# A change to a kernel

A Trainium2 kernel in raw Bass. Each change is traced through the code before it is run; then its result is given, and at the end why.

## The inputs

From the reference program:

~~~python
D_MODEL = 1024
BATCH = 1
SEQ = 128
DEPTH = 2
DEC_BATCH = 1
DEC_SEQ = 512
PAST_LEN = 128
GRID_W = 64
CHUNK = 128
N_MIXERS = 2
N_A = (DEPTH + 1) // 2
N_B = DEPTH // 2
A_HEADS = 4
A_DV = D_MODEL // A_HEADS
A_DK = A_DV // 2
A_IN = 2 * A_HEADS * A_DK + 2 * A_HEADS * A_DV + 4 * A_HEADS
A_FBIAS_LO = 3.0
A_FBIAS_HI = 6.0
B_HEADS = 8
B_DK = D_MODEL // B_HEADS
B_DV = 2 * D_MODEL // B_HEADS
B_IN = 2 * B_HEADS * B_DK + 2 * B_HEADS * B_DV
B_DECAY_BASE = 5.0
ROPE_BASE = 10000.0
D_FF = ((8 * D_MODEL // 3 + 127) // 128) * 128
CONV_W = 3
EPS = 1e-6
kernel_name = 'hybrid_mlstm_retention_diffusion_step'
F32 = jnp.float32
_drawn_inputs = setup_inputs
def setup_inputs(seed: int = 0) -> dict:
    key = jax.random.key(seed)
    ks = jax.random.split(key, 32)
    nrm = lambda k, shape, s: jax.random.normal(k, shape, F32) * s
    f_bias = jnp.linspace(A_FBIAS_LO, A_FBIAS_HI, A_HEADS, dtype=F32)
    b_gate = nrm(ks[10], (N_A, 4, A_HEADS), 0.1)
    b_gate = b_gate.at[:, 1].add(f_bias).at[:, 3].add(f_bias)
    decay = B_DECAY_BASE + jnp.arange(B_HEADS, dtype=F32) + nrm(ks[14], (N_B, 2, B_HEADS), 0.1)
    return {
        'x_prompt': nrm(ks[0], (BATCH, SEQ, D_MODEL), 1.0),
        'x_sample': nrm(ks[1], (DEC_BATCH, DEC_SEQ, D_MODEL), 1.0),
        'state_mlstm_C': nrm(ks[2], (DEC_BATCH, N_A, 2, A_HEADS, A_DK, A_DV), 0.5),
        'state_mlstm_n': nrm(ks[3], (DEC_BATCH, N_A, 2, A_HEADS, A_DK), 0.5),
        'state_mlstm_m': nrm(ks[4], (DEC_BATCH, N_A, 2, A_HEADS), 1.0),
        'state_ret_S': nrm(ks[5], (DEC_BATCH, N_B, 2, B_HEADS, B_DK, B_DV), 1.0),
        'c': nrm(ks[6], (DEC_BATCH, D_MODEL), 1.0),
        'c_ctx': nrm(ks[7], (D_MODEL,), 1.0),
        'norm_gain': 1.0 + nrm(ks[8], (DEPTH, 4, D_MODEL), 0.02),
        'ada_w': nrm(ks[9], (DEPTH, D_MODEL, 6 * D_MODEL), 0.5 * D_MODEL ** -0.5),
        'ada_b': nrm(ks[11], (DEPTH, 6 * D_MODEL), 0.1),
        'ml_w_in': nrm(ks[12], (N_A, D_MODEL, A_IN), D_MODEL ** -0.5),
        'ml_b_gate': b_gate,
        'ml_norm': 1.0 + nrm(ks[13], (N_A, A_HEADS, A_DV), 0.02),
        'ml_w_out': nrm(ks[15], (N_A, A_HEADS * A_DV, D_MODEL), (A_HEADS * A_DV) ** -0.5),
        'ret_w_in': nrm(ks[16], (N_B, D_MODEL, B_IN), D_MODEL ** -0.5),
        'ret_decay': decay,
        'ret_norm': 1.0 + nrm(ks[17], (N_B, B_HEADS, B_DV), 0.02),
        'ret_w_out': nrm(ks[18], (N_B, B_HEADS * B_DV, D_MODEL), (B_HEADS * B_DV) ** -0.5),
        'ffn_w_up': nrm(ks[19], (DEPTH, D_MODEL, 2 * D_FF), D_MODEL ** -0.5),
        'ffn_conv': nrm(ks[20], (DEPTH, CONV_W, 2 * D_FF), 0.5),
        'ffn_conv_b': nrm(ks[21], (DEPTH, 2 * D_FF), 0.02),
        'ffn_w_down': nrm(ks[22], (DEPTH, D_FF, D_MODEL), D_FF ** -0.5),
    }
def setup_inputs(seed=0):
    import zlib
    import numpy as np
    out = dict(_drawn_inputs(seed))
    spreads = {}
    factors = {'ml_norm': 7.803, 'ret_norm': 8.0, 'ffn_conv_b': 4.188}
    for name, (base, spread) in spreads.items():
        noise = np.random.default_rng([zlib.crc32(name.encode()), seed]).standard_normal(out[name].shape)
        drawn = base * np.exp(spread * noise) if base else spread * noise
        out[name] = __import__('jax').numpy.asarray(drawn.astype(out[name].dtype))
    for name, factor in factors.items():
        out[name] = (out[name] * factor).astype(out[name].dtype)
    return out
~~~

## The kernel

This version passes the check below. Parts that the changes do not touch are left out, as marked.

~~~python
from contextlib import ExitStack, contextmanager
import math
import numpy as np
import concourse.bass as bass
from concourse import mybir
F32 = mybir.dt.float32
F32R = mybir.dt.float32r
ACT = mybir.ActivationFunctionType
ALU = mybir.AluOpType
ds = bass.ds
P = 128
D_MODEL = 1024
# ... lines 13 to 15 left out
TOK = PROMPT + SAMPLE
HALF = TOK // 2
CH = TOK // P
# ... lines 19 to 60 left out
def hybrid_step(nc, x_prompt, x_sample, st_C, st_n, st_m, st_S, c_lat, c_ctx, norm_gain, ada_w, ada_b,
# ... lines 62 to 64 left out
    with ExitStack() as ctx:
# ... lines 66 to 202 left out
        AT = ctx.enter_context(nc.psum_tensor("AT", [P, 4, 512], F32))
# ... lines 204 to 225 left out
        early_full, early_made = [sem("early_full0"), sem("early_full1")], [sem("early_made0"), sem("early_made1")]
# ... lines 227 to 244 left out
        hn_ready, ht_full, h_ready = sem("hn_ready"), sem("ht_full"), sem("h_ready")
# ... lines 246 to 259 left out
        GROUPS = [A_HEADS // 2, B_HEADS // 2]
# ... lines 261 to 654 left out
        def _(a):
# ... lines 656 to 801 left out
            for layer in range(DEPTH):
# ... lines 803 to 910 left out
                else:
                    scn_h, stg = Tally(), Tally()
                    scn_h.n, stg.n = A_HEADS, A_HEADS
                    def ret_group(g, last, after=None, led=False):
                        evac_qkv(after=after, led=led)
                        for hh in range(2):
# ... lines 917 to 928 left out
                            elif not last:
# ... lines 930 to 938 left out
                            if last and hh == 1:
# ... lines 940 to 944 left out
                            if not last:
# ... lines 946 to 1086 left out
        def _(v):
# ... lines 1088 to 1218 left out
            for layer in range(DEPTH):
# ... lines 1220 to 1302 left out
                def head_tail(tile, hh, col, gates, from_psum, split_next, turning=(), apart=1024):
# ... lines 1304 to 1320 left out
                    for vh in range(2):
                        ins = v.scalar_tensor_tensor(
                            hT[:, tile + vh, :] if isinstance(tile, int) else
                            hT[:, ds(tile + vh, 1), :].rearrange("p a t -> p (a t)"),
                            ATf[:, vh * apart:vh * apart + TOK],
# ... lines 1326 to 1384 left out
                                                            ALU.mult, ALU.add))
                                if n < 3:
                                    link(ins)
                            ins.then_inc(st_ready, 1)
                        if hh == 0:
                            low_unit(1)
                        elif h == A_HEADS - 1:
                            low_unit(3)
                        for c in range(CH):
                            b = 2 * (c % 2)
                            v.wait_ge(o_full, CH * h + c + 1)
                            den = AT[:, b:b + 2, DV]
                            link(v.scalar_tensor_tensor(dn[:, :], den, -1.0, eqcol[:, c, h:h + 33:32], ALU.mult, ALU.max))
                            link(v.tensor_tensor(dn[:, :], den, dn[:, :], ALU.max))
                            link(v.reciprocal(dn[:, :], dn[:, :]))
                            link(v.tensor_scalar(hn[:, c, :], AT[:, b, 0:DV], dn[:, 0:1], None, ALU.mult))
                            v.scalar_tensor_tensor(hn[:, c, :], AT[:, b + 1, 0:DV], dn[:, 1:2], hn[:, c, :],
                                                   ALU.mult, ALU.add).then_inc(o_free, 1)
                            v.wait_ge(o_free, CH * h + c + 1)
                            ins = v.bn_stats(stats[:, c, :], hn[:, c, :])
                        link(ins)
                        head_tail(2 * h, hh, norm_col + 2 * h, EVACS_BEFORE_ML + 7 * (h // 2) + 6 + hh, False,
                                  hh if h < A_HEADS - 2 else None, OUT0_ORDER[0:2] if h == A_HEADS - 1 else (),
                                  TOK if h == A_HEADS - 1 else 1024)
                else:
                    scnt, dcnt, ocnt, gcount, swn = (Tally() for _ in range(5))
                    scnt.n = A_HEADS
                    dcnt.n = 2 * A_HEADS
                    ocnt.n = CH * A_HEADS
                    gcount.n = EVACS_BEFORE_RET
                    sin_n, sout_n = Tally(), Tally()
                    sout_n.n = 64 * A_HEADS
                    def ret_group(g, last, first=False):
                        for s in (2, 3):
                            low_unit(s)
                        if first:
                            ret_tables()
                        v.wait_ge(swap_in, swn.add(64))
                        cos = rope[:, 0:SAMPLE].unsqueeze(1).to_broadcast([P, 4, SAMPLE])
                        sin = rope[:, SAMPLE:].unsqueeze(1).to_broadcast([P, 4, SAMPLE])
                        v.tensor_tensor(swapped[:, :, :], swapped[:, :, :], sin, ALU.mult)
                        link(v.tensor_tensor(qk[:, :, PROMPT:TOK], qk[:, :, PROMPT:TOK], cos, ALU.mult))
                        v.tensor_tensor(qk[:, :, PROMPT:TOK], qk[:, :, PROMPT:TOK], swapped[:, :, :],
                                        ALU.add).then_inc(rope_ready, 1)
                        low_unit(0)
                        for hh in range(2):
                            head = g * 2 + hh
                            hd.add()
                            if first and hh == 0:
                                ret_diagonal()
                            v.wait_ge(score_full, scnt.add())
                            v.tensor_tensor(Pm[:, :, :], chunks(0), Dm[:, ds(head, 1), :].to_broadcast([P, CH, P]),
                                            ALU.mult).then_inc(p_ready, 1)
                            v.wait_ge(ds_full, dcnt.add())
                            v.wait_ge(ret_state_in, sin_n.add(32))
                            v.wait_ge(state_out, sout_n.now())
                            sout_n.add(32)
                            for d in range(2):
                                ins = v.tensor_copy(Sout[:, d, :], ATf[:, d * 1024:d * 1024 + DV])
                            ins.then_inc(out_staged, 1)
                            for n in range(1, 4):
                                for d in range(2):
                                    at = d * 1024 + n * DV
                                    ins = v.scalar_tensor_tensor(Sst[:, d, n, :], Sst[:, d, n - 1, :],
                                                                 cdcol[:, d, ds(head, 1)],
                                                                 ATf[:, at:at + DV], ALU.mult, ALU.add)
                                if n < 3:
                                    link(ins)
                            ins.then_inc(st_ready, 1)
                            if hh == 0:
                                low_unit(1)
                            elif last:
                                for k in range(4):
                                    low_h(k)
                                low_unit(3)
                                for k in range(4, 8):
                                    low_h(k)
                            v.wait_ge(o_full, ocnt.add())
                            for c in range(CH):
                                ins = v.bn_stats(stats[:, c, :], ATf[:, c * DV:(c + 1) * DV])
# ... lines 1465 to 1471 stand in the diff
                              h1=(highs[1], 3)) as g:
                        ret_group(g + 1, False)
                    ret_group(GROUPS[1] - 1, True)
                    pjn.add(14 * GROUPS[1] - 2)
                    for s in range(SLOTS):
                        outs[s].add(GROUPS[1] * (4, 4, CH, 1)[s])
                if layer == 0:
                    for k in OUT0_ORDER[2:]:
                        low_h(k)
                    for u in range(2):
                        v.wait_ge(h_split[u], highs[u].add())
                        v.tensor_tensor(turn_low[u][:, :], turn[u][:, :], OUT0_HIGH[u].bitcast(F32), ALU.subtract
                                        ).then_inc(l_split[u], 1)
                    v.wait_ge(row_in, ROWS_IN[0])
                    for c in range(CH):
                        v.wait_ge(run_done, CH + c + 1)
                        post_of_bank(0, 0, c, FIRST_BANKS[0][c])
                    for s in range(2):
                        low_lead(s, w_high[s], w_low[s])
                    v.wait_ge(x_back, 16 * CH)
                    for kind, c in END_STEPS:
                        end_step(0, kind, c, FIRST_BANKS[1])
                        if (kind, c) == ("u", 2):
                            modulate(P_OUT)
                            pre_factor(1, 0)
                            v.tensor_copy(wait_here[:, :], eps[:, :]).then_inc(factor_ready, 1)
                else:
                    for k in range(10, 2 * B_HEADS):
                        low_h(k)
                    for u in range(OUT1_UNITS - 2):
                        if u == 3:
                            modulate(P_TURN)
                            v.wait_ge(row_out, 160)
                            pre_factor(1, 1)
                            post_factor(1, 1)
                            v.tensor_copy(wait_here[:, :], eps[:, :]).then_inc(factor_ready, 2)
                            v.wait_ge(row_in, ROWS_IN[1] + 64)
                            for c in range(CH):
                                v.wait_ge(run_done, RUNS_AT[2] + CH * u + c + 1)
                                post_of_bank(2, 0, c, OUT_BANKS[0][c])
                        low_out1(u + 2)
                        if u >= 4:
                            low_lead(u - 4, lead_high_ret[u - 4], w_low[u - 4])
                    v.wait_ge(x_back, 16 * (CH + 1))
                    v.wait_ge(row_in, ROWS_IN[2])
                    for kind, c in END_STEPS:
                        end_step(2, kind, c, OUT_BANKS[1])
                def taps(t, b, led=False, early=False):
                    if led:
                        src, done = AT[:, 2 * b:2 * b + 2, :], lead_taps
                    else:
                        s = pjn.n % 2
                        pjn.add()
                        src, done = PJ[:, s, :, :], pj_free[s]
                    cut = LEAD if led or early else HALF
                    v.wait_ge(conv_begun, cvn.add())
                    pieces = ((0, 0, 1, PROMPT), (0, PROMPT, (cut - PROMPT) // GRID_W, GRID_W),
                              (1, 0, (TOK - cut) // GRID_W, GRID_W))
                    for tap in (0, 2):
                        scalar = cols[:, ds(t + (COL_CONV + (layer * 3 + tap) * 2 * FT + b * FT), 1)]
                        for bank, lo, n, w in pieces:
                            z = src[:, bank, lo:lo + n * w].rearrange("p (r w) -> p r w", w=w)
                            o = conv[:, b, bank * cut + lo:bank * cut + lo + n * w].rearrange("p (r w) -> p r w", w=w)
                            o, z = (o[:, :, 1:w], z[:, :, 0:w - 1]) if tap == 0 else (o[:, :, 0:w - 1], z[:, :, 1:w])
                            ins = v.scalar_tensor_tensor(o, z, scalar, o, ALU.mult, ALU.add)
                        if tap == 0:
                            link(ins)
                    ins.then_inc(done, 1)
                    return (done, 2 * layer + b + 1) if led else (done, free[s].add())
                def up_pair(t, tile, slot, led=False, early=False, wide=UNIT):
                    taps(t, 0, led, early)
                    if early:
                        low_weights(slot)
                    v.wait_ge(*taps(t, 1, led, early))
                    v.wait_ge(gelu_ready, gen.add())
                    v.tensor_tensor(conv[:, 1, :], conv[:, 0, :], conv[:, 1, :], ALU.mult).then_inc(prod_ready, 1)
                    if not early:
                        low_weights(slot, wide)
                    v.wait_ge(acth_ready, gen.now())
                    at = ds(tile, 1)
# ... lines 1552 to 1606 left out
        def _(pe):
# ... lines 1608 to 1694 left out
            def chunk_run(high, low, of_high, of_low, k0, nk, c, bank, first, last):
                for k in range(nk):
                    at = slice(k * WIDE, (k + 1) * WIDE)
                    for n, (x, w) in enumerate(((of_high, high), (of_high, low), (of_low, high))):
                        ins = pe.matmul(bank, x[:, k0 + k, c * P:(c + 1) * P], w[:, at],
                                        start=(first and k == 0 and n == 0), stop=(last and k == nk - 1 and n == 2))
# ... lines 1701 to 1788 left out
            for layer in range(DEPTH):
# ... lines 1790 to 1819 left out
                def turn_in_gate():
# ... lines 1821 to 1823 left out
                    turn_back()
# ... lines 1825 to 1875 left out
                def turn_back(apart=1024):
                    pe.wait_ge(hn_ready, hnn.add())
                    for vh in range(2):
                        for c in range(CH):
                            at = vh * apart + c * P
                            ins = pe.transpose(ATf[:, at:at + P], hn[:, c, vh * P:(vh + 1) * P], ident)
                    ins.then_inc(ht_full, 1)
# ... lines 1883 to 1895 left out
                def out_unit(u, chunks_of, steps=()):
                    if 0 in chunks_of:
                        pe.wait_ge(l_split[u % 2], splits[u % 2].add())
                        pe.wait_ge(htl_ready, KT + u % 4 * 4 + 4)
                    for c in chunks_of:
                        if u == 4:
                            if c == 0:
                                pe.wait_ge(mod_ready, P_TURN + 1)
                            elif c >= 2:
                                pe.wait_ge(bank_read, READ_AT[2] + (3, 2, 4)[c - 2])
                                pe.wait_ge(y_squared, 20 + (3, 2, 4)[c - 2])
                        if u == 0 and c == 3:
                            pe.wait_ge(h_ready, A_HEADS + B_HEADS)
                        out_run(u, c).then_inc(run_done, 1)
                        for k in steps.get(c, ()) if steps else ():
                            early_step(TURN_N + k, P_TURN, k)
                        if u == 3 and c == 0:
                            ada_turn(P_TURN)
# ... lines 1914 to 1917 left out
                if layer == 0:
# ... lines 1919 to 1921 left out
                    for g in range(GROUPS[0]):
                        last = g == GROUPS[0] - 1
# ... lines 1924 to 1928 left out
                        for hh in range(2):
# ... lines 1930 to 1942 left out
                            in_pieces = not (hh == 1 and last)
# ... lines 1944 to 1959 left out
                                for n in range(4):
                                    c = n if d == 0 or n == 0 else CH - n
                                    ins = pe.matmul(AT[:, n, 0:DV + 1], kz[d][:, c, :], vt[:, c, hh, :], start=True, stop=True)
                                ins.then_inc(ds_full, 1)
                            if in_pieces:
                                project_piece(piece_slot, 1 - hh, range(6, KT))
                            else:
                                out_raw(2)
                            pe.wait_ge(st_ready, 2 * h + 2)
                            pe.wait_ge(qz_ready, 2 * h + 2)
                            for c in range(CH):
                                if c >= 2:
                                    pe.wait_ge(o_free, CH * h + c - 1)
                                for d in range(2):
                                    o = AT[:, 2 * (c % 2) + d, 0:DV + 1]
                                    ins = pe.matmul(o, W[:, d, c, :], vt[:, c, hh, :], start=True, stop=(c == 0))
                                    if c:
                                        ins = pe.matmul(o, qz[d][:, c - 1, :], Cst[:, d, c - 1 if d == 0 else CH - 1 - c, :],
                                                        start=False, stop=True)
                                ins.then_inc(o_full, 1)
                            if hh == 0:
                                turn_in_gate()
                            elif not last:
                                q_tile(1)
                            else:
                                out_raw(3)
                                pe.wait_ge(o_free, CH * A_HEADS - 1)
                                out_raw(4)
                            if hh == 1:
                                turn_back(TOK if last else 1024)
                else:
                    full[0].add()
                    full[1].add()
                    lead_tokens(1, lead_high_ml, ring_low, (0, P), 256)
                    hrn.n = scn.n = A_HEADS
                    stc.n, qzn.n = 2 * A_HEADS, 2 * A_HEADS
                    pe.wait_ge(ml_zero, 6)
                    def ret_group(last, led=False):
                        kv(None, led)
                        pe.wait_ge(rope_ready, ron.add())
                        for hh in range(2):
                            pe.wait_ge(h_ready, hrn.now())
                            hrn.add()
                            scores(hh)
                            gate_slot = None
                            if hh == 0:
                                gate(0)
                            elif not last:
                                gate(3)
                            else:
                                gate_slot = pj_slot()
                                project_piece(gate_slot, 1, range(0, 4), 1)
                            pe.wait_ge(p_ready, scn.add())
                            pe.wait_ge(kz_ready, scn.now())
                            for d in range(2):
                                for n in range(4):
                                    c = n if d == 0 or n == 0 else CH - n
                                    at = d * 1024 + n * DV
                                    ins = pe.matmul(ATf[:, at:at + DV], kz[d][:, c, :], vt[:, c, hh, 0:DV],
                                                    start=True, stop=True)
                            ins.then_inc(ds_full, 1)
                            if hh == 0:
                                gate(1)
                            elif not last:
                                q_tile(0)
                            else:
                                project_piece(gate_slot, 1, range(4, KT), 1)
                            pe.wait_ge(st_ready, stc.add())
                            pe.wait_ge(qz_ready, qzn.add(2))
                            for c in range(CH):
                                o = ATf[:, c * DV:(c + 1) * DV]
                                ins = pe.matmul(o, Pm[:, c, :], vt[:, c, hh, 0:DV], start=True, stop=(c == 0))
                                if c:
                                    for d in range(2):
                                        ins = pe.matmul(o, qz[d][:, c - 1, :], Sst[:, d, c - 1 if d == 0 else CH - 1 - c, :],
                                                        start=False, stop=(d == 1))
                            ins.then_inc(o_full, 1)
                            if hh == 0:
                                turn_in_gate()
                            elif not last:
# ... lines 2040 to 2048 stand in the diff
                              **per(2, 2, 1, 1)):
                        ret_group(False)
                    ret_group(True)
                if layer == 0:
                    pe.wait_ge(l_split[1], splits[1].add())
                    for half in range(2):
                        pe.wait_ge(htl_ready, 2 * half + 2)
                        for c in range(CH):
                            ins = chunk_run(w_high[1][:, half * 2 * WIDE:], ring_low[3][:, half * 2 * WIDE:], h_both[:, 0:KT, :],
                                            h_both[:, KT:, :], 4 + 2 * half, 2, c, FIRST_BANKS[0][c], False, half == 1)
                            if half == 1:
                                ins.then_inc(run_done, 1)
                    early_step(2 * KT, P_OUT, 0)
                    def run(i, c):
                        if c == 0:
                            pe.wait_ge(l_split[i], splits[i].add())
                            pe.wait_ge(htl_ready, KT)
                        if i == 0 and c != 1:
                            pe.wait_ge(bank_read, (1, 0, 3, 2, 4)[c])
                            pe.wait_ge(y_squared, (1, 0, 3, 2, 4)[c])
                        return chunk_run(OUT0_HIGH[i], turn_low[i], h_both[:, 0:KT, :], h_both[:, KT:, :], 4 * i, 4, c,
                                         FIRST_BANKS[1][c], i == 0, i == 1)
                    last_runs(0, run)
# ... lines 2072 to 2078 stand in the diff
                        out_unit(u, range(CH))
                    def run(i, c):
                        if c == 0:
                            pe.wait_ge(l_split[i], splits[i].add())
                        return out_run(6 + i, c)
                    last_runs(2, run)
                    lead_tokens(2, lead_high_ret, w_low, (0, KT * P), P)
                def down_run(part, n, c):
                    nh, k0, nk = LAST_UNITS[part][n]
                    return chunk_run(w_high[n % 2], w_low[n % 2], act_high, act_low, k0, nk, c, PART_BANKS[part][nh][c],
                                     n % 3 == 0, n % 3 == 2)
                def bank_free(part, nh, c):
                    read = READ_AT[2 * layer + 1]
                    if part == 0 and nh == 1:
                        if c == 0:
                            pe.wait_ge(pj_free[1], free[1].now())
                        elif c >= 2:
                            pe.wait_ge(bank_read, read + c - 1)
                    elif nh == 0:
                        if c == 0 and read + 10 * part > 0:
                            pe.wait_ge(bank_read, read + 10 * part)
                        elif c == CH - 1:
                            pe.wait_ge(pj_free[0], free[0].now())
                    elif c < 2:
                        pe.wait_ge(bank_read, read + 10 + 2 * c + 1)
                    elif c == 2:
                        pe.wait_ge(pj_free[1], free[1].now())
                def last_down(part):
                    assert pjn.n % 2 == 0
                    units = LAST_UNITS[part]
                    for n, (nh, k0, nk) in enumerate(units):
                        if part == 1 and n == 4:
                            break
                        pe.wait_ge(l_split[n % 2], splits[n % 2].add())
                        for c in range(CH):
                            if n % 3 == 0:
                                bank_free(part, nh, c)
                            if n < 3 and c == 0:
                                pe.wait_ge(act_ready, FT * layer + HALVES[0] * part + k0 + nk)
                            down_run(part, n, c).then_inc(run_done, 1)
                            if part == 0 and layer == 0:
                                for k in GAP_AT.get(CH * n + c, ()):
                                    if k == 0:
                                        pe.wait_ge(pj_free[0], free[0].now())
                                    early_step(GAP_N + k, P_GAP, k)
                                if n == 3 and c == 0:
                                    ada_turn(P_GAP)
                    if part == 0:
                        pe.wait_ge(bank_read, READ_AT[2 * layer + 1] + 7)
                        if layer == 0:
                            pe.wait_ge(mod_ready, P_GAP + 1)
                        return
                    def run(i, c):
                        if c == 0:
                            pe.wait_ge(l_split[i], splits[i].add())
                        return down_run(1, 4 + i, c)
                    last_runs(2 * layer + 1, run)
                for kind, turns, first in FFN:
                    out_per = 2 if kind == "up" else 1
                    def ffn_unit(j):
                        pe.wait_ge(l_split[j], splits[j].add())
                        for b in range(2):
                            s = pj_slot()
                            project_split(w_high[j], w_low[j], KT, b * KT * P, P, u_high, u_low, s).then_inc(made[j], 1)
                    if kind == "down":
                        last_down(int(first > 0))
                        continue
                    begun = int(first == 0)
                    with loop(pe, turns - begun, pjn=(pjn, 2 * out_per), f0=(free[0], out_per), f1=(free[1], out_per),
                              sp0=(splits[0], 1), sp1=(splits[1], 1)):
                        for j in range(2):
                            ffn_unit(j)
                for s in range(2):
                    full[s].add(FT + 2 * len(LAST_UNITS[0]))
_INS = ['x_prompt', 'x_sample', 'state_mlstm_C', 'state_mlstm_n', 'state_mlstm_m', 'state_ret_S', 'c', 'c_ctx',
        'norm_gain', 'ada_w', 'ada_b', 'ml_w_in', 'ml_b_gate', 'ml_norm', 'ml_w_out', 'ret_w_in', 'ret_decay',
        'ret_norm', 'ret_w_out', 'ffn_w_up', 'ffn_conv', 'ffn_conv_b', 'ffn_w_down']
_OUTS = [(1, PROMPT, D_MODEL), (1, SAMPLE, D_MODEL), (1, 1, 2, A_HEADS, DK, DV), (1, 1, 2, A_HEADS, DK),
         (1, 1, 2, A_HEADS), (1, 1, 2, B_HEADS, DK, DV)]
def shape_constants():
# ... lines 2159 to 2202 left out
~~~

## The check

Each version is built for the chip and then run in the instruction-level simulator with its race detector on. The run must end, and the outputs must be finite and agree with the reference within bounds. A version can fail by a data race, a semaphore race, a deadlock, NaN or inf, wrong values, a read of memory that it has not written, or a refusal by the build. The simulator fills memory that was never written with NaN and refuses most reads of bytes that still belong to an earlier tile.

## Change 1, to the kernel above

~~~diff
--- before.py
+++ after.py
@@ -1465,7 +1465,7 @@
                             link(ins)
                             gcount.add(6 if hh == 0 else 1)
                             head_tail(g * 4 + 2 * hh, hh, g * 4 + (norm_col + 2 * hh), gcount.now(), True,
-                                      (2 if hh == 0 else None) if last else hh, range(8, 10) if last and hh == 1 else ())
+                                      (2 if hh == 0 else None) if last else hh, range(8, 10) if last and hh == 1 else (), apart=TOK if last and hh == 1 else 1024)
                     ret_group(0, False, True)
                     with loop(v, GROUPS[1] - 2, own=(own, 9), hd=(hd, 2), sc=(scnt, 2), dc=(dcnt, 2), oc=(ocnt, 2),
                               gc=(gcount, 7), sw=(swn, 64), si=(sin_n, 64), so=(sout_n, 64), h0=(highs[0], 3),
@@ -2040,9 +2040,9 @@
                                 q_tile(1)
                             else:
                                 pe.wait_ge(pj_free[0], free[0].now())
-                                out_unit(0, range(2))
+                                out_unit(0, (0, 1, 4))
                             if hh == 1:
-                                turn_back()
+                                turn_back(TOK if last else 1024)
                     ret_group(False, True)
                     with loop(pe, GROUPS[1] - 2, pjn=(pjn, 14), f0=(free[0], 7), f1=(free[1], 7), h=(hrn, 2), sc=(scn, 2),
                               st=(stc, 2), qz=(qzn, 4), hn=(hnn, 2), ro=(ron, 1), sp0=(splits[0], 3), sp1=(splits[1], 3),
@@ -2072,7 +2072,7 @@
                     lead_tokens(0, w_high, w_low, (0, KT * P), P)
                 else:
                     pe.wait_ge(pj_free[1], free[1].now())
-                    out_unit(0, range(2, CH), {3: (0,), 4: (1,)})
+                    out_unit(0, (2, 3), {2: (0,), 3: (1,)})
                     out_unit(1, range(CH), {0: (2,), 2: (3,), 4: (4,)})
                     out_unit(2, range(CH), {0: (5,), 2: (6,), 4: (7,)})
                     for u in range(3, OUT1_UNITS - 2):
~~~

### Trace

1. Hunk 1 (Vector): the last head's `head_tail` gets `apart=TOK`, so its second read starts at ATf column 640, not 1024. Hunk 2 (PE): `out_unit(0, range(2))` becomes chunks 0, 1, 4, and the last `turn_back` uses TOK. Hunk 3 (PE): unit 0 finishes with chunks 2, 3, and early steps 0 and 1 move from after chunks 3, 4 to after chunks 2, 3. Touched: AT banks, `run_done`, `ht_full`, `h_ready`, the early-step bank.

2. Do both sides agree on `apart`? PE passes TOK when `last` and hh == 1; Vector uses `last and hh == 1`. The hh == 0 head goes through `turn_in_gate`, which calls `turn_back()` with 1024, and Vector keeps 1024. The keyword follows positional arguments and is declared. They match.

3. Layout with TOK = 640: vh 0 writes 0..639, vh 1 writes 640..1279. Starts for vh 1 are 640, 768, 896, 1024, 1152; no 128-wide transpose crosses a 512-column boundary. Banks 0, 1 and 2 are filled and bank 3 is untouched. The last mLSTM head reads the same way. Legal.

4. Is chunk 4 safe before `turn_back`? `OUT_BANKS` is left out. `PJ[:, s, :, :]` supplies four banks and AT four. Units 0 to 3 keep five chunks accumulating at once, so beside PJ at least one AT bank is used. The retention output `ATf[:, c * DV:(c + 1) * DV]` covers 0..1279, banks 0 to 2. The state products reach 2047, but Vector reads them before `st_ready`, on which PE waits. AT bank 3 is thus free before the transposes. If chunk 4 holds bank 3, neither the transposes nor the tail touches it, which fits the new layout.

5. Chunk 4's operands: `if 0 in chunks_of` still takes `l_split` and `htl_ready` at KT + 4 once, before chunk 0. Vector issues `low_h(k)` for k 0..3 before waiting for this `o_full`, so no cycle arises there. `steps=()` is guarded. Unit 0 raises `run_done` 3 + 2 = 5 times, as 2 + 3 did; the visible chunk-by-chunk reader starts at unit 3, whose order is unchanged.

6. Chunks 2 and 3 follow `pe.wait_ge(pj_free[1], free[1].now())`. Chunk 3 also takes `pe.wait_ge(h_ready, A_HEADS + B_HEADS)`, value 12, at the end of the last head's tail.

7. What did that wait cover for the early steps? Before: chunk 2, wait for 12, chunk 3, step 0, chunk 4, step 1. After: chunk 2, step 0, wait for 12, chunk 3, step 1. `early_step(TURN_N + k, P_TURN, k)` with k = 0 is now issued before the wait.

8. Where does step 0 write? The definition is left out. Its matmul result must be in PSUM, since PE has no other output. It cannot share the five banks of chunks 0 to 4, which stay open through unit 3. If those are four PJ banks and AT bank 3, what remains is AT banks 0, 1, 2. Unit 4 supports this: chunk 0 waits on `mod_ready`, as though taking over the turn's bank, while chunks 2 to 4 wait for reads of first-set chunks.

9. Those three banks hold the last transposes. Vector reads `ATf[:, vh * apart:vh * apart + TOK]`: vh 0 spans banks 0 and 1, vh 1 spans banks 1 and 2. Each of the three candidate banks is read by the tail, so no choice among them avoids the overlap.

10. Does another visible wait order the step after those reads? `htl_ready` at KT + 4 comes from `low_h` 0..3, before the tail. `pj_free[1]` concerns projection evacuation. `ht_full` goes PE to Vector, the opposite direction. `h_ready` comes one chunk too late. An early-weight semaphore inside the omitted helper could only help if raised after the tail; no printed line shows that. PE completion order keeps the step after the transposes, not after Vector's reads.

11. Consequence: PE may write a bank while Vector still reads it. The Trainium skill's PSUM page says a TensorE write and a VectorE read of one bank and quadrant at once is a collision, disjoint columns included; the hardware does not arbitrate. Step 1 remains after the wait.

12. The apart change, the chunk-4 move and the counters close on the printed lines, subject to the omitted bank table. The riskiest access is early step 0 ahead of the `h_ready` wait, and no printed line orders it. A PSUM race between that matmul and the last tail's reads is the forecast; the omitted helper leaves some doubt.

Verdict before the run: it fails with a data race (chance of passing: 30 in 100).

### Result

The version failed with a data race.

~~~text
PsumBankConflict: PSUM bank conflict (core 0): DVE READ(AT) and the earlier PE WRITE(AT) both use PSUM bank 5, partitions 0-31, and nothing orders them: the earlier instruction is PE instruction #7238 and engine DVE is only synchronized with PE instructions through #7225.
Prior Instruction I-10729 :  PE Matmult wait:S[early_full0]>=192 out=[dt.float32@AT_set+512:[[2048, 32], [1, 512]]] in=[dt.float32@turn0_set:[[2048, 128], [1, 512]], dt.float32@silu_c_set:[[46, 128], [1, 32]]] start_tensor_calc=True stop_tensor_calc=False tile_size=(128, 32) tile_position=(0, 0) 
Current Instruction I-4504 : DVE TensorScalarPtr wait:S[ht_full]>=12 out=[dt.float32@hT_set+8960:[[10240, 128], [1, 640]]] in=[dt.float32@AT_set:[[2048, 128], [1, 640]], dt.float32@cols_set+102:[[640, 128], [1, 1]], dt.float32@uT_set+3840:[[5120, 128], [1, 640]]] op0=AluOpType.mult reverse0=False op1=AluOpType.mult reverse1=False apply_transpose=False is_tensor_scalar_addr=False is_scalar_tensor_tensor=True is_tensor_tensor_scan=False negate_second_output=False 
~~~

## Trying a fix

Steps 7 to 11 found this. I-10729 is step 0 (`early_full0`, `turn0_set`), writing AT+512, bank 5; I-4504 is the tail's vh 0 read, columns 0..639. DVE's synchronization ends at PE #7225, before #7238. Step 0 must follow chunk 3's `h_ready` wait.

~~~diff
--- before.py
+++ after.py
@@ -2073,5 +2073,5 @@
                 else:
                     pe.wait_ge(pj_free[1], free[1].now())
-                    out_unit(0, (2, 3), {2: (0,), 3: (1,)})
+                    out_unit(0, (2, 3), {3: (0, 1)})
                     out_unit(1, range(CH), {0: (2,), 2: (3,), 4: (4,)})
                     out_unit(2, range(CH), {0: (5,), 2: (6,), 4: (7,)})
~~~

Both early steps now follow chunk 3, so PE passes `h_ready` 12 before either writes bank 5, as it did before the change. Step order, `run_done` counts, the hoisted chunk 4 and `apart=TOK` stay. Back-to-back steps use the same semaphores in the same order. The remaining risk is the left-out `OUT_BANKS`: chunk 4 likely holds AT bank 3, and another bank there would expose a second conflict. Chance of passing: 86 in 100.

The patched version passed the check.

The run confirms that early step 0 needs the `h_ready` wait in front of it; the patched version was not run on a chip. The patch cures the fault and gives up only step 0's place ahead of that wait; step 1 stays after chunk 3, and the hoisted chunk 4 and `apart=TOK` stay. That chunk 4 holds AT bank 3 rested on the left-out `OUT_BANKS`, and the run does not show which bank it has.

## Why change 1 failed

A write to a PSUM bank must come after a wait that covers the bank's last reader on another engine; the Trainium skill's PSUM page gives the rule per bank and quadrant. Before the change, step 0 hung on chunk 3, behind `if u == 0 and c == 3`. A chip could be harmed: such a collision is not arbitrated, and the matmul can also overwrite columns that the tail has not read.

The trace in hindsight. The forecast was right. Step 7 decided it by seeing that step 0 now precedes the `h_ready` wait; steps 9 and 10 completed it. Steps 4 and 8 rested on left-out lines: `OUT_BANKS` and `early_step` are not printed, so AT banks 0, 1 and 2 as the remaining candidates was inference. The message settles the choice for step 0 as AT bank 1. Step 6 took the twelfth `h_ready` increment to be "at the end of the last head's tail" without printed lines; the patched version, ordered by that wait, supports it. Step 10's doubt about a wait inside the helper is settled: the matmul waits on `early_full0`, and the checker found no ordering. The `apart` change and the move of chunk 4 in steps 2 to 5 also stand in the patched version.

To carry over. When side work is rehung on another iteration of a loop whose waits are conditional on the index, check which wait used to stand between it and the last reader of the PSUM bank that it writes.
